# A change to a kernel

A Trainium2 kernel in Tile. Each change is traced through the code before it is run; then its result is given, and at the end why.

## The inputs

From the reference program:

~~~python
D_MODEL = 1024
BATCH = 1
SEQ = 512
DEPTH = 1
MLA_HEADS = 8
MLA_Q_LORA = 256
MLA_KV_LORA = 128
MLA_NOPE = 64
MLA_ROPE = 32
MLA_V = 64
MLA_QK = MLA_NOPE + MLA_ROPE
MLA_WIDTH = MLA_HEADS * MLA_V
ROPE_THETA = 10000.0
FOX_HEADS = 8
FOX_HEAD_DIM = 64
FOX_WIDTH = FOX_HEADS * FOX_HEAD_DIM
Q_BLOCK = 128
IN_SPLIT_SIZES = (MLA_Q_LORA, MLA_KV_LORA, MLA_ROPE, FOX_WIDTH, FOX_WIDTH, FOX_WIDTH, FOX_HEADS, D_MODEL, D_MODEL)
IN_COLS = MLA_Q_LORA + MLA_KV_LORA + MLA_ROPE + 3 * FOX_WIDTH + FOX_HEADS + 2 * D_MODEL
N_EXPERTS = 64
N_GROUPS = 8
TOPK_GROUPS = 4
TOP_K = 6
D_EXPERT = 256
D_SHARED = 256
ROUTED_SCALE = 2.5
EXPERT_BLOCK = 128
N_MOD = 6
NORM_EPS = 1e-6
NEG_INF = -1e30
HEAD_DIM = 64
H_NSA = 4
H_DIL = 6
H_SB = 6
DIL_PAIRS = ((128, 1), (512, 4), (2048, 16))
N_DIL_GROUPS = len(DIL_PAIRS)
H_PER_DIL = H_DIL // N_DIL_GROUPS
CMP_LEN = 32
CMP_STRIDE = 16
CMP_HIDDEN = 128
SEL_BLOCK = 64
SEL_TOPK = 16
WIN_NSA = 512
D_FF = 4 * D_MODEL
RMS_EPS = 1e-6
def setup_inputs(seed=0):
    out = dict(first_inputs(seed))
    for name, value in second_inputs(seed + 1).items():
        if name != "x":
            out[name + "_2"] = value
    return out
def setup_inputs(seed=0):
    import zlib
    import numpy as np
    out = dict(_drawn_inputs(seed))
    spreads = {}
    factors = {'g_mix_norm': 3.141,
     'g_q_lat': 8.0,
     'g_kv_lat': 6.682,
     'norm_mix_2': 4.624,
     'norm_mlp_2': 3.387,
     'qk_gain_nsa_2': 8.0,
     'qk_gain_dil_2': 8.0,
     'cmp_pe_2': 2.871}
    for name, (base, spread) in spreads.items():
        noise = np.random.default_rng([zlib.crc32(name.encode()), seed]).standard_normal(out[name].shape)
        drawn = base * np.exp(spread * noise) if base else spread * noise
        out[name] = jnp.asarray(drawn.astype(out[name].dtype))
    for name, factor in factors.items():
        out[name] = (out[name] * factor).astype(out[name].dtype)
    return out
~~~

## The kernel

This version passes the check below. Parts that the changes do not touch are left out, as marked.

~~~python
import math
from contextlib import ExitStack
import numpy as np
import concourse.bass as bass
import concourse.tile as tile
from concourse import mybir
from concourse.bass import ds
from concourse._compat import with_exitstack
F32 = mybir.dt.float32
F32R = mybir.dt.float32r
BF = mybir.dt.bfloat16
I32 = mybir.dt.int32
U32 = mybir.dt.uint32
AF = mybir.ActivationFunctionType
OP = mybir.AluOpType
AX = mybir.AxisListType
T, D, NCH = 512, 1024, 4
KC = D // 128
NEG = -1e30
EPS = 1e-6
def const_table():
    p = np.arange(128)
# ... lines 23 to 44 left out
    def __init__(self, hi, lo):
        self.hi, self.lo = hi, lo
class Kern:
    def __init__(self, ctx, tc, I, out):
        self.ctx, self.tc, self.nc, self.I, self.out = ctx, tc, tc.nc, I, out
        self.keep = ctx.enter_context(tc.tile_pool(name="keep", bufs=1))
        self.wp = ctx.enter_context(tc.tile_pool(name="wp", bufs=1))
        self.ps = ctx.enter_context(tc.tile_pool(name="ps", bufs=1, space=bass.MemoryType.PSUM))
    RAW, HALF = 2048, 1024
    NHI, NLO = 3, 3
    def raw(self, n):
        return self.rp.tile([128, self.RAW], F32, name="raw", bufs=self.nraw)[:, :n]
    def hilo(self, n):
        hi = self.wp.tile([128, self.HALF], F32R, name="whi", bufs=self.NHI)[:, :n]
        lo = self.wp.tile([128, self.HALF], F32R, name="wlo", bufs=self.NLO)[:, :n]
        return hi, lo
    def acc(self, name="acc"):
        return self.ps.tile([128, 512], F32, name=name, tag="acc", bufs=4)
    def sps(self, name="s"):
        return self.ps.tile([128, 512], F32, name=name, tag="s", bufs=2)
    def tps(self, name="t"):
        return self.ps.tile([128, 512], F32, name=name, tag="t", bufs=2)
    def split(self, src, hi, lo):
        self.nc.scalar.activation(hi, src, AF.Copy)
        self.nc.vector.tensor_tensor(lo, src, hi.bitcast(F32), op=OP.subtract)
    def order(self, a, b):
        self.tc.add_manual_dep(b.ins, a.ins.name, mybir.DependencyInfo(
            mybir.DependencyClass.NoSync, mybir.DependencyReason.DATA), reason="order")
    def load_w(self, w, c0, n, k0=0, nk=KC):
        r = self.raw(nk * n).rearrange("p (k n) -> p k n", n=n)
        self.nc.sync.dma_start(r, w.rearrange("(k p) n -> p k n", p=128)[:, k0:k0 + nk, c0:c0 + n])
        return r
    def split_w(self, r):
        _, nk, n = r.shape
        hi, lo = self.hilo(nk * n)
        hi = hi.rearrange("p (k n) -> p k n", n=n)
        lo = lo.rearrange("p (k n) -> p k n", n=n)
        self.split(r, hi, lo)
        return Split(hi, lo)
    def mm3(self, out, lh, ll, rh, rl, start, stop):
        mm = self.nc.tensor.matmul
        mm(out, lh, rh, start=start, stop=False)
        mm(out, lh, rl, start=False, stop=False)
        mm(out, ll, rh, start=False, stop=stop)
    def stream(self, w, c0, n, nk=KC, k0=0):
        r = self.load_w(w, c0, n, k0, nk)
        h = min(nk, self.HALF // n)
        parts = [self.split_w(r[:, j:j + h]) for j in range(0, nk, h)]
        class B:
            def hi(_, k, s):
                return parts[k // h].hi[:, k % h, s]
            def lo(_, k, s):
                return parts[k // h].lo[:, k % h, s]
        return B()
    def proj(self, out, wb, s, act, nk=KC, k0=0, nk_total=None):
        tot = nk_total or nk
        for k in range(nk):
            self.mm3(out, wb.hi(k, s), wb.lo(k, s), act.hi[:, k0 + k, :], act.lo[:, k0 + k, :],
                     start=(k0 + k == 0), stop=(k0 + k == tot - 1))
    def rowcast(self, dst, src_row):
        self.nc.sync.dma_start(dst, src_row.to_broadcast(dst.shape))
    def consts(self):
        nc, keep, I = self.nc, self.keep, self.I
        self.cst = keep.tile([128, 8], F32, name="cst")
        nc.sync.dma_start(self.cst, I["cst"][:, :8])
        with self.tc.tile_pool(name="cs", bufs=1) as tp:
            jp = tp.tile([128, 128], I32, name="jp")
            nc.gpsimd.iota(jp, pattern=[[1, 128]], base=0, channel_multiplier=-1)
            self.ident = keep.tile([128, 128], F32, name="ident")
            nc.vector.tensor_scalar(self.ident, jp[:, :128], 0.0, None, op0=OP.is_equal)
            self.identb = keep.tile([128, 128], BF, name="identb")
            nc.vector.tensor_copy(self.identb, self.ident)
            self.cmask = keep.tile([128, 128], BF, name="cmask")
            nc.vector.tensor_scalar(self.cmask, jp[:, :128], 0.0, NEG, op0=OP.is_gt, op1=OP.mult)
            self.before = keep.tile([128, 128], BF, name="before")
            nc.vector.tensor_scalar(self.before, jp[:, :128], 0.0, None, op0=OP.is_gt)
            self.onesb = keep.tile([128, 128], BF, name="onesb")
            nc.vector.memset(self.onesb, 1.0)
            self.ones = keep.tile([128, 128], F32, name="ones")
            nc.vector.memset(self.ones, 1.0)
        self.eps = keep.tile([128, 1], F32, name="eps")
        nc.vector.memset(self.eps, EPS)
        rows = self.keep.tile([96, 128], F32, name="rows")
        nc.vector.memset(rows, 0.0)
        self.col0 = {}
        at = 0
# ... lines 131 to 137 left out
        self.cols = keep.tile([128, 96], F32, name="cols")
        nc.vector.tensor_copy(self.cols, pc[:, :96])
        self.cond = keep.tile([128, 8], F32, name="cond")
        self.act_last = nc.scalar.activation(self.cond, self.cols[:, :8], AF.Silu)
    def col(self, name, j):
        return self.cols[:, self.col0[name] + j:self.col0[name] + j + 1]
    def mod_first(self, pool, between):
        nc, I = self.nc, self.I
        condb = pool.tile([128, KC, 32], F32, name="condb", tag="w2k", bufs=4)
        nc.vector.tensor_copy(condb, self.cond[:, :, None].to_broadcast([128, KC, 32]))
        row = pool.tile([1, 2048], F32, name="brow", tag="o3")
# ... lines 149 to 160 left out
        sm = pool.tile([128, 512], F32, name="msm", tag="w2k", bufs=4)
# ... lines 162 to 165 left out
        mc = pool.tile([128, 4, 4], F32, name="mc")
# ... lines 167 to 169 left out
        nc, I = self.nc, self.I
# ... lines 171 to 188 left out
    def rsqrt(self, y, ms, t):
        v = self.nc.vector
        v.tensor_scalar(y.bitcast(I32), ms.bitcast(I32), -0.5, 1597463007.0, op0=OP.mult, op1=OP.add)
        v.tensor_scalar(ms, ms, -0.5, None, op0=OP.mult)
        for _ in range(3):
            v.tensor_tensor(t, y, y, op=OP.mult)
            v.tensor_tensor(t, t, ms, op=OP.mult)
            v.scalar_tensor_tensor(y, t, 1.5, y, op0=OP.add, op1=OP.mult)
    def rstd(self, srcs, st, scr, width=D, after=None):
        nc, n = self.nc, len(srcs)
        for j, src in enumerate(srcs):
            d = nc.scalar.activation(scr(j), src, AF.Square, accum_out=st[:, j:j + 1])
            if after is not None:
                self.order(after, d)
        ms = st[:, 0:n]
        nc.vector.tensor_scalar(ms, ms, 1.0 / width, EPS, op0=OP.mult, op1=OP.add)
        self.rsqrt(st[:, 2 * n:3 * n], ms, st[:, n:2 * n])
        return [st[:, 2 * n + j:2 * n + j + 1] for j in range(n)]
    def softmax_p(self, wk, s_ps, n):
        nc = self.nc
        st = wk.tile([128, 4], F32, name="st", tag="st", bufs=12)
        nc.vector.tensor_reduce(st[:, 1:2], s_ps[:, :n], axis=AX.X, op=OP.max, negate=True)
        P = wk.tile([128, 512], F32, name="P", tag="P", bufs=4)
        nc.scalar.activation(P[:, :n], s_ps[:, :n], AF.Exp, bias=st[:, 1:2], accum_out=st[:, 2:3])
        nc.vector.reciprocal(st[:, 3:4], st[:, 2:3])
        return P, st
    def to_pt(self, P, PT, i):
        nc = self.nc
        t = self.tps()
        for kb in range(i + 1):
            nc.tensor.transpose(t[:, kb * 128:(kb + 1) * 128], P[:, kb * 128:(kb + 1) * 128], self.ident)
        dst = PT[:, :i + 1, i * 128:(i + 1) * 128]
        src = t[:, :(i + 1) * 128].rearrange("p (k q) -> p k q", q=128)
        nc.scalar.activation(dst, src, AF.Copy)
    def causal_pair(self, wk, qs, ks, vs, o):
        nc = self.nc
        PTs = []
        for hs in range(2):
            PT = wk.tile([128, 4, 512], F32, name="PT", tag="PT", bufs=2)
# ... lines 228 to 242 left out
    def rope_pos(self, pool):
        self.pos = pool.tile([128, 512], I32, name="ri", tag="w2k", bufs=4)
        self.rowcast(self.pos, self.I["positions"])
    def rope_tables(self, pool):
        nc, pi = self.nc, self.pos
        tab = pool.tile([128, 4, 512], F32, name="rope", tag="o2")
# ... lines 249 to 257 left out
        for name, off in (("cos", 0.25), ("sin", 0.0)):
            kk = pool.tile([128, 512], F32, name="kk", tag="w2k", bufs=4)
# ... lines 260 to 274 left out
    def phase_a(self):
        nc, tc, I = self.nc, self.tc, self.I
        self.modd = tc.dram_tile([4, D], F32, name="modd")
        right = ExitStack()
        self.rp, self.nraw = right.enter_context(tc.tile_pool(name="ar", bufs=1, side="right")), 3
        hp = right.enter_context(tc.tile_pool(name="ah", bufs=1, side="right"))
        hT = Split(hp.tile([128, KC, T], F32R, name="hh", tag="hh"), hp.tile([128, KC, T], F32R, name="hl", tag="hl"))
        att = ExitStack()
        ap = att.enter_context(tc.tile_pool(name="aa", bufs=1, side="right"))
        def unit(name, dt=F32):
            return ap.tile([128, 2, 512], dt, name=name, tag="u4", bufs=12)
        def w2k(name):
            return ap.tile([128, 512], F32, name=name, tag="w2k", bufs=4)
# ... lines 288 to 296 left out
        NL = 424
        wr = w.rearrange("(k p) n -> p k n", p=128)
        lraw, lws = [], {}
        def lat_load(h):
            r = ap.tile([128, 4, NL], F32, name="lraw", tag="PT", bufs=2)
            nc.sync.dma_start(r[:, :, 0:416], wr[:, 4 * h:4 * h + 4, 0:416])
            nc.sync.dma_start(r[:, :, 416:424], wr[:, 4 * h:4 * h + 4, 1952:1960])
            lraw.append(r)
        def lat_w(j):
            if j not in lws:
                lws[j] = self.split_w(lraw[j // 2][:, 2 * (j % 2):2 * (j % 2) + 2])
            return lws[j]
        mc = self.mod_first(ap, lambda: (lat_load(0), lat_w(0), lat_w(1)))
        lat_load(1)
        st = ap.tile([128, 12], F32, name="xst")
# ... lines 312 to 316 left out
        scc = ap.tile([128, KC], F32, name="scc")
        nc.vector.scalar_tensor_tensor(scc, mc[:, 8:16], 1.0, self.cols[:, g0:g0 + KC], op0=OP.add, op1=OP.mult)
        for k in range(KC):
            t = (self.tps, self.sps)[k % 2]()
            for i in range(NCH):
                d = nc.tensor.transpose(t[:, i * 128:(i + 1) * 128], xs[i][:, k * 128:(k + 1) * 128], self.ident)
                self.order(self.mod_last, d)
            f = w2k("hf")
            if k % 2:
                nc.scalar.activation(f, t, AF.Identity, scale=scc[:, k:k + 1], bias=mc[:, k:k + 1])
            else:
                nc.vector.tensor_scalar(f, t, scc[:, k:k + 1], mc[:, k:k + 1], op0=OP.mult, op1=OP.add)
            self.split(f, hT.hi[:, k, :], hT.lo[:, k, :])
        ql = ap.tile([128, 4, T], F32R, name="ql", tag="o0")
        kl = ap.tile([128, 4, T], F32R, name="kl", tag="o1")
# ... lines 332 to 342 left out
            def __getitem__(_, i):
                return lts[i[1] // 2][i[0], i[1] % 2, i[2]]
        lat = Lat()
        ls = ap.tile([128, 24], F32, name="ls")
# ... lines 347 to 352 left out
        bf = ap.tile([128, 8], F32, name="bf")
        self.rowcast(bf, I["b_forget"])
        lf = ap.tile([128, 4, 8], F32, name="lf")
        for c in range(NCH):
            nc.vector.tensor_scalar(lat[:, c, 0:256], ps[c][:, 0:256], ls[:, 16 + c:17 + c], None, op0=OP.mult)
            nc.scalar.activation(lat[:, c, 256:384], ps[c][:, 256:384], AF.Copy, scale=ls[:, 20 + c:21 + c])
            nc.scalar.activation(lat[:, c, 384:416], ps[c][:, 384:416], AF.Copy)
            nc.vector.tensor_tensor(lf[:, c, :], ps[c][:, 416:424], bf, op=OP.add)
        for j, (o, jo, gn, gj) in enumerate(((qlat, 0, "g_q_lat", 0), (qlat, 1, "g_q_lat", 1), (kvlat, 0, "g_kv_lat", 0))):
# ... lines 362 to 364 left out
            f = ap.tile([128, 512], F32, name="lf_", tag="w2k", bufs=4)
# ... lines 366 to 370 left out
        t12 = ap.tile([64, 512], F32, name="t12", tag="w2k", bufs=4)
        nc.vector.tensor_tensor(t12[0:32], t[:32], cos[0:32], op=OP.mult)
        nc.vector.tensor_tensor(t12[32:64], t[:32], sin[0:32], op=OP.mult)
        sel = ap.tile([64, 96], F32, name="sel")
# ... lines 375 to 380 left out
        fb = ap.tile([128, 4, 512], F32, name="fb", tag="o3")
# ... lines 382 to 386 left out
        def forget():
            z = ap.tile([128, 4, 8], F32, name="z")
            e = ap.tile([128, 4, 8], F32, name="ze")
            nc.scalar.activation(e, lf, AF.Abs)
            nc.scalar.activation(e, e, AF.Exp, scale=-1.0)
            nc.scalar.activation(e, e, AF.Ln, bias=1.0)
            nc.vector.scalar_tensor_tensor(z, lf, 0.0, e, op0=OP.min, op1=OP.subtract)
            pF = self.tps()
# ... lines 395 to 398 left out
            nc.scalar.activation(Fp, pF[:8], AF.Copy)
            nc.scalar.activation(Fn, pF[:8], AF.Copy, scale=-1.0)
            return Fp, Fn
        jp = ap.tile([128, 512], I32, name="jp", tag="w2k", bufs=4)
        nc.gpsimd.iota(jp, pattern=[[1, 512]], base=0, channel_multiplier=-1)
        ucat = w2k("ucat")
        nc.vector.tensor_scalar(ucat, jp, 0.0, None, op0=OP.is_ge)
        Fp, Fn = forget()
        fqt, fkt, fvt = [], [], []
        def fox_qk(g, parts=(0, 1)):
            for tl, base, F, row in [((fqt, 416, Fp, 64), (fkt, 928, Fn, 65))[j] for j in parts]:
                wb = self.stream(w, base + g * 256, 256)
                for j in range(2):
# ... lines 412 to 418 left out
                    sc = 0.125 if tl is fqt else 1.0
                    nc.scalar.activation(t[0:64, 0, :], p[0:64], AF.Copy, scale=sc)
                    nc.scalar.activation(t[0:64, 1, :], p[64:128], AF.Copy, scale=sc)
        fox_qk(0, (0,))
        wq = self.load_w(I["w_q_up"][0], 0, 768, 0, 2)
# ... lines 424 to 443 left out
        for pr in range(4):
# ... lines 445 to 453 left out
            for u in range(2):
# ... lines 455 to 457 left out
                for k in range(2):
                    s = slice(h * 96, (h + 1) * 96)
                    self.mm3(p[:96], wqs[k].hi[:, s], wqs[k].lo[:, s], qlat.hi[:, k, :], qlat.lo[:, k, :],
                             k == 0, k == 1)
                nc.scalar.activation(qt[0:64, u, :], p[0:64], AF.Copy, scale=msc)
                t2 = ap.tile([96, 512], F32, name="t2", tag="w2k", bufs=4)
                nc.vector.tensor_tensor(t2[64:96], px[j * 32:(j + 1) * 32], sin[j * 32:(j + 1) * 32], op=OP.mult)
# ... lines 465 to 484 left out
        om = Split(ap.tile([128, 4, T], F32R, name="omh", tag="o0"), ap.tile([128, 4, T], F32R, name="oml", tag="o1"))
        of = Split(ap.tile([128, 4, T], F32R, name="ofh", tag="o2"), ap.tile([128, 4, T], F32R, name="ofl", tag="o3"))
        def heads_of(qt, kt, vt, pr, n, o):
            self.causal_pair(ap, [qt[pr][:n, u, :] for u in range(2)], [kt[pr][:n, u, :] for u in range(2)],
                             [lambda kb, j=pr % 2 * 2 + u: vt[pr // 2][:, kb, j * 64:(j + 1) * 64] for u in range(2)],
                             Split(o.hi[:, pr, :], o.lo[:, pr, :]))
        def mla_pair(pr):
            heads_of(q_t, k_t, v_t, pr, 96, om)
        def fox_v(g):
            wb = self.stream(w, 1440 + g * 256, 256)
            fv = unit("fv").rearrange("p a (b n) -> p (a b) n", n=256)
            fvt.append(fv)
            for c in range(NCH):
                p = self.acc()
                cc = slice(c * 128, (c + 1) * 128)
                for k in range(KC):
                    self.mm3(p[:, :256], hT.hi[:, k, cc], hT.lo[:, k, cc], wb.hi(k, ar), wb.lo(k, ar),
                             k == 0, k == KC - 1)
                nc.scalar.activation(fv[:, c, :], p[:, :256], AF.Copy)
        def fox_pair(pr):
            heads_of(fqt, fkt, fvt, pr, 66, of)
        gt = []
        def gates(b):
            t = unit("gt")
            gt.append(t)
            wb = self.stream(w, 1960 + b * 256, 256)
            for j in range(2):
                p = self.acc()
                self.proj(p, wb, slice(j * 128, (j + 1) * 128), hT)
                nc.scalar.activation(t[:, j, :], p, AF.Tanh, scale=0.5)
        mods = []
        for j in range(2, 6):
            acc = []
            def first(q, j=j, acc=acc):
                if not acc:
                    acc.extend(self.mod_steps(j, ap.tile([128, D], F32, name="macc")))
                acc[q]()
            mods += [lambda q=q, f=first: f(q) for q in range(4)]
        def mod_some(n):
            for _ in range(n):
                mods.pop(0)()
# ... lines 526 to 555 left out
        mg = Split(hp.tile([128, KC, T], F32R, name="mgh", tag="hh"), hp.tile([128, KC, T], F32R, name="mgl", tag="hl"))
        for b in range(4):
            wa = self.stream(I["w_o_mla"][0], b * 256, 256, nk=4)
            wf = self.stream(I["w_o_fox"][0], b * 256, 256, nk=4)
            for j in range(2):
# ... lines 561 to 565 left out
                f = ap.tile([128, 512], F32, name="mf", tag="w2k", bufs=4)
                f2 = ap.tile([128, 512], F32, name="mf2", tag="w2k", bufs=4)
                nc.vector.scalar_tensor_tensor(f, gt[m // 2][:, m % 2, :], 1.0, pa, op0=OP.add, op1=OP.mult)
                nc.vector.scalar_tensor_tensor(f2, gt[4 + m // 2][:, m % 2, :], 1.0, pf, op0=OP.add, op1=OP.mult)
                nc.vector.tensor_tensor(f, f, f2, op=OP.add)
                nc.scalar.activation(mg.hi[:, m, :], f, AF.Copy, scale=0.5)
                nc.vector.scalar_tensor_tensor(mg.lo[:, m, :], f, 0.5, mg.hi[:, m, :].bitcast(F32),
                                               op0=OP.mult, op1=OP.subtract)
# ... lines 574 to 576 left out
        with tc.tile_pool(name="wo", bufs=1, side="right") as wo:
            mgate = wo.tile([128, D], F32, name="mgate")
            for half in range(2):
# ... lines 580 to 595 left out
                for c in range(2):
                    for n in range(2):
                        s = slice(n * 512, (n + 1) * 512)
                        f = wo.tile([128, 512], F32, name="of", bufs=2)
# ... lines 600 to 603 left out
    def open_mid(self):
        self.mid = self.ctx.enter_context(self.tc.tile_pool(name="mid", bufs=1))
        self.xres = self.mid.tile([128, NCH, D], F32, name="xres")
        self.mods = ExitStack()
        mp = self.mods.enter_context(self.tc.tile_pool(name="mods", bufs=1))
        self.gff = mp.tile([128, D], F32, name="gff")
        self.shf = mp.tile([128, D], F32, name="shf")
        self.af = mp.tile([128, D], F32, name="af")
    def ffn_mod(self, pool):
        g = pool.tile([128, D], F32, name="gfn")
        self.rowcast(g, self.I["g_ffn_norm"])
        self.rowcast(self.af, self.modd[2:3, :])
        self.rowcast(self.shf, self.modd[1:2, :])
        self.rowcast(self.gff, self.modd[3:4, :])
        self.nc.vector.scalar_tensor_tensor(self.af, self.af, 1.0, g, op0=OP.add, op1=OP.mult)
    NBR = 9
    AHEAD = 2
    def expert_loads(self, e, dyn=False):
        nc, I = self.nc, self.I
# ... lines 623 to 628 left out
        tiles = []
# ... lines 630 to 639 left out
    def slot_info(self, cols, ne, base, pay, out):
        nc, ep = self.nc, self.ep
        pi = self.sps("pi")
        for j in range(ne):
            oh = ep.tile([128, NCH, 128], BF, name="oh", bufs=2)
# ... lines 645 to 650 left out
        t = ep.tile([128, 8, 8], F32, name="sli", bufs=2)
        nc.vector.tensor_copy(t[:, :ne, 0:7], v)
        t = t[:, :ne]
        a = ep.tile([128, 8, 3], F32, name="slj", bufs=2)[:, :ne]
# ... lines 655 to 661 left out
    def gather(self, xg, tok):
        return self.nc.gpsimd.indirect_dma_start(
            out=xg, out_offset=None, in_=self.h2d, in_offset=bass.IndirectOffsetOnAxis(ap=tok, axis=0),
            bounds_check=T - 1, oob_is_err=False)
    def expert_in(self, ws, xg):
        nc, ep = self.nc, self.ep
        xT = Split(ep.tile([128, KC, 128], F32R, name="xth", bufs=2), ep.tile([128, KC, 128], F32R, name="xtl", bufs=2))
# ... lines 669 to 681 left out
        hs = ep.tile([128, 256], F32, name="hs", bufs=2)
# ... lines 683 to 685 left out
    def expert_out(self, hs, ws, row, gate):
# ... lines 687 to 690 left out
        hT = ep.tile([128, 2, 128], F32, name="hT", bufs=2)
        nc.vector.tensor_copy(hT, t[:, :256].rearrange("p (j n) -> p j n", j=2))
        y = ep.tile([128, D], F32, name="y", bufs=2)
        for n in range(2):
# ... lines 695 to 699 left out
            else:
                nc.scalar.activation(y[:, :512], p, AF.Copy, scale=gate)
        return nc.gpsimd.indirect_dma_start(
            out=self.yd, out_offset=bass.IndirectOffsetOnAxis(ap=row, axis=0), in_=y, in_offset=None,
            bounds_check=T * 6 - 1, oob_is_err=False)
    def phase_b(self):
        nc, tc, I = self.nc, self.tc, self.I
        xr = self.xres
        E = 64
        bwx = ExitStack()
        self.rp, self.nraw = bwx.enter_context(tc.tile_pool(name="bw", bufs=1)), self.NBR
        loads = {e: self.expert_loads(e) for e in range(self.AHEAD)}
        rt = bwx.enter_context(tc.tile_pool(name="rt", bufs=1))
# ... lines 713 to 715 left out
        hp = hd.enter_context(tc.tile_pool(name="bh", bufs=1, side="right"))
        hT = Split(hp.tile([128, KC, T], F32R, name="h2h"), hp.tile([128, KC, T], F32R, name="h2l"))
        for i in range(NCH):
            st = hp.tile([128, 3], F32, name="st2", bufs=2)
            h2 = hp.tile([128, D], F32, name="h2", tag="h2", bufs=2)
            scr = hp.tile([128, D], F32, name="scr2", tag="scr", bufs=1)
# ... lines 722 to 735 left out
        lg = hp.tile([64, 512], F32, name="lg")
# ... lines 737 to 740 left out
        sco = hp.tile([128, NCH, E], F32, name="sco")
        nc.scalar.activation(sco, pt[:, :256].rearrange("p (c e) -> p c e", c=NCH), AF.Sigmoid)
        br = hp.tile([128, E], F32, name="br")
        self.rowcast(br, I["b_router"])
        cho = hp.tile([128, NCH, E], F32, name="cho")
        nc.vector.tensor_tensor(cho, sco, br[:, None, :].to_broadcast([128, NCH, E]), op=OP.add)
        it = hp.tile([128, 64], I32, name="it")
        nc.gpsimd.iota(it, pattern=[[1, 64]], base=0, channel_multiplier=0)
        i64 = hp.tile([128, 64], F32, name="i64")
        nc.vector.tensor_copy(i64, it)
        g8 = hp.tile([128, NCH, 8, 8], F32, name="g8")
# ... lines 752 to 754 left out
        gs = hp.tile([128, NCH, 8], F32, name="gs")
        nc.vector.tensor_tensor(gs, g8[:, :, :, 0], g8[:, :, :, 1], op=OP.add)
        gm = hp.tile([128, NCH, 8], F32, name="gm")
        gi = hp.tile([128, NCH, 8], U32, name="gi")
        gif = hp.tile([128, NCH, 8], F32, name="gif")
# ... lines 760 to 763 left out
        gk = hp.tile([128, NCH, 8], F32, name="gk")
        g1 = hp.tile([128, NCH, 8], F32, name="g1")
# ... lines 766 to 776 left out
        em = hp.tile([128, NCH, 8], F32, name="em")
        ei = hp.tile([128, NCH, 8], U32, name="ei")
        eif = hp.tile([128, NCH, 8], F32, name="eif")
# ... lines 780 to 783 left out
        M = hp.tile([128, NCH, E], F32, name="M")
        kx = hp.tile([128, NCH, E], F32, name="kx")
        o = hp.tile([128, NCH, E], F32, name="o1", bufs=2)
# ... lines 787 to 789 left out
        for j in range(1, 6):
            o = hp.tile([128, NCH, E], F32, name="o1", bufs=2)
# ... lines 792 to 795 left out
        sm = hp.tile([128, NCH, 2], F32, name="sm")
# ... lines 797 to 800 left out
        Mb = hp.tile([128, NCH, E], BF, name="Mb")
# ... lines 802 to 808 left out
        posm = rt.tile([128, NCH, E], F32, name="posm")
# ... lines 810 to 815 left out
        cnt = rt.tile([1, E + 1], I32, name="cnt")
        nc.vector.tensor_copy(cnt[:, :E], pc[0:1, :E])
        nc.vector.tensor_reduce(cnt[:, E:E + 1], pc[0:1, :E], axis=AX.X, op=OP.max)
        pay = rt.tile([128, NCH, E, 7], BF, name="pay")
        ip = hp.tile([128, 1], I32, name="ip")
        nc.gpsimd.iota(ip, pattern=[[0, 1]], base=0, channel_multiplier=1)
        ipf = hp.tile([128, 1], F32, name="ipf")
# ... lines 823 to 833 left out
        for b in range(4):
            ib_ = hp.tile([128, 128], I32, name="iob", bufs=2)
            nc.gpsimd.iota(ib_, pattern=[[1, 128]], base=128 * b, channel_multiplier=0)
            t = rt.tile([128, 128], BF if b == 0 else F32, name=f"iota{b}")
# ... lines 838 to 840 left out
        hs = Split(hp.tile([128, 2, T], F32R, name="shh"), hp.tile([128, 2, T], F32R, name="shl"))
        sgs = []
        for j in range(2):
            p = self.acc()
            self.proj(p, wg, slice(j * 128, (j + 1) * 128), hT)
            sg = hp.tile([128, 512], F32, name="sg", tag="h2", bufs=2)
# ... lines 847 to 855 left out
        for n in range(2):
            wd = self.stream(I["w_sh_down"][0], n * 512, 512, nk=2)
            s = slice(n * 512, (n + 1) * 512)
            for c in range(NCH):
# ... lines 860 to 863 left out
                f = hp.tile([128, 512], F32, name="shf", tag="scr", bufs=1)
# ... lines 865 to 868 left out
        self.ep = ep = ex.enter_context(tc.tile_pool(name="be", bufs=1, side="right"))
        xgs = []
        for j in range(3):
            t = ep.tile([128, D], F32, name=f"xg{j}")
            nc.vector.memset(t, 0.0)
            xgs.append(t)
        tok = ep.tile([128, E], I32, name="tok")
        row = ep.tile([128, E], I32, name="row")
        gate = ep.tile([128, E], F32, name="gate")
        scat = []
        def info(b):
            s = slice(b * 8, (b + 1) * 8)
            self.slot_info(lambda j: posm[:, :, b * 8 + j], 8, 0, lambda j, c: pay[:, c, b * 8 + j, :],
                           (tok[:, s], row[:, s], gate[:, s]))
        def out(e, hs):
            d = self.expert_out(hs, loads.pop(e), row[:, e:e + 1], gate[:, e:e + 1])
            for o in scat:
                tc.declare_no_dep(d.ins, o.ins, reason="rows of the buffer are unique")
            scat.append(d)
# ... lines 888 to 903 left out
        with tc.If(mx > 128):
            with tc.For_i(0, E) as e:
                c4 = ep.tile([128, NCH], F32, name="c4")
                nc.vector.tensor_copy(c4, posm[:, :, ds(e, 1)].rearrange("p c o -> p (c o)"))
                p4 = ep.tile([128, NCH, 7], BF, name="p4")
                nc.vector.tensor_copy(p4, pay[:, :, ds(e, 1), :].rearrange("p c o f -> p (c o) f"))
                ne = nc.values_load(cnt[0:1, ds(e, 1)], min_val=0, max_val=T)
                for b in range(1, NCH):
                    with tc.If(ne > 128 * b):
                        ws = self.expert_loads(e, dyn=True)
                        o1 = ep.tile([128, 1], I32, name="o_tok")
                        o2 = ep.tile([128, 1], I32, name="o_row")
                        o3 = ep.tile([128, 1], F32, name="o_gate")
# ... lines 917 to 921 left out
        with tc.tile_pool(name="cb", bufs=1) as cp:
            gfin = cp.tile([128, D], F32, name="gfin")
            self.rowcast(gfin, I["g_final"].rearrange("(o d) -> o d", o=1))
            yv = self.yd.rearrange("(t k) d -> t k d", k=6)
            for i in range(NCH):
                yt = cp.tile([128, 6, D], F32, name="yt", bufs=2)
# ... lines 928 to 934 left out
                st = cp.tile([128, 3], F32, name="st3", bufs=2)
# ... lines 936 to 938 left out
    def norm_chunk(self, pool, i, gname, hT, after=None):
# ... lines 940 to 942 left out
        xn = pool.tile([128, D], F32, name="xn", tag="xn", bufs=2)
        st = pool.tile([128, 3], F32, name="nst", bufs=2)
        rs = self.rstd([x], st, lambda j: xn, after=after)[0]
        nc.vector.tensor_scalar(xn, x, rs, None, op0=OP.mult)
        for h in range(2):
# ... lines 948 to 951 left out
            f = pool.tile([128, 4, 128], F32, name="nf", tag="nf", bufs=2)
            nc.vector.tensor_tensor(f, t.rearrange("p (k n) -> p k n", k=4),
                                    self.cols[:, g0 + 4 * h:g0 + 4 * h + 4, None].to_broadcast([128, 4, 128]),
                                    op=OP.mult)
            sl = (slice(None), slice(4 * h, 4 * h + 4), slice(i * 128, (i + 1) * 128))
            self.split(f, hT.hi[sl], hT.lo[sl])
    def qk_norm(self, pool, p, gcol, dst):
        nc = self.nc
        n = p.shape[-1]
        sq = pool.tile([128, 512], F32, name="qsq", tag="w2k", bufs=3)[:, :n]
        nc.scalar.activation(sq, p, AF.Square)
        tot = self.tps()
        nc.tensor.matmul(tot[:, :n], self.bd, sq, start=True, stop=True)
        r = pool.tile([128, 512], F32, name="qr", tag="w2k", bufs=3)[:, :n]
        nc.scalar.activation(r, tot[:, :n], AF.Ln, bias=self.eps, scale=1.0 / 64)
        nc.scalar.activation(r, r, AF.Exp, scale=-0.5)
        t = pool.tile([128, 512], F32, name="qt", tag="w2k", bufs=3)[:, :n]
        nc.vector.tensor_tensor(t, r, r, op=OP.mult)
        nc.vector.scalar_tensor_tensor(t, tot[:, :n], -0.5 / 64, t, op0=OP.mult, op1=OP.mult)
        nc.vector.scalar_tensor_tensor(r, t, 1.5, r, op0=OP.add, op1=OP.mult)
        for u in range(2):
            if dst[u] is None:
                continue
            s = slice(u * 64, (u + 1) * 64)
            nc.vector.scalar_tensor_tensor(dst[u], p[s], gcol[u][s], r[s], op0=OP.mult, op1=OP.mult)
    def phase_c(self):
        nc, tc, I = self.nc, self.tc, self.I
        ar = slice(0, None)
        xr = self.xres
        rx = ExitStack()
        self.rp, self.nraw = rx.enter_context(tc.tile_pool(name="cr", bufs=1)), 3
        right = ExitStack()
        hp = right.enter_context(tc.tile_pool(name="chp", bufs=1, side="right"))
        hT = Split(hp.tile([128, KC, T], F32R, name="c_hh", tag="hh"), hp.tile([128, KC, T], F32R, name="c_hl", tag="hl"))
        cat = hp.tile([128, 6, T], F32, name="cat")
# ... lines 987 to 989 left out
        with tc.tile_pool(name="cn", bufs=1, side="right") as np_:
# ... lines 991 to 993 left out
        ap = att.enter_context(tc.tile_pool(name="ca", bufs=1, side="right"))
        cst = I["cst"][:, 8:8 + 22 * 512].rearrange("p (a n) -> p a n", a=22)
        def w2k(name, dt=F32):
            return ap.tile([128, 512], dt, name=name, tag="w2k", bufs=3)
        def unit(name):
            return ap.tile([128, 2, 512], F32, name=name, tag="u4", bufs=6)
        bd = self.bd = ap.tile([128, 128], F32, name="bd")
# ... lines 1001 to 1003 left out
        g = ap.tile([128, 6], F32, name="gains")
# ... lines 1005 to 1007 left out
        gq = ap.tile([128, 2], F32, name="gq")
        nc.vector.tensor_scalar(gq[:, 0:1], g[:, 0:1], 0.125, None, op0=OP.mult)
        nc.vector.tensor_scalar(gq[:, 1:2], g[:, 4:5], 0.125, None, op0=OP.mult)
        gk = ap.tile([128, 1], F32, name="gk")
# ... lines 1012 to 1014 left out
        for j in range(3):
            f = w2k("mkf")
            nc.sync.dma_start(f, cst[:, 13 + j, :])
            m = ap.tile([128, 512], BF, name=f"mk{j}")
            nc.vector.tensor_copy(m, f)
            mk.append(m)
        cm = ap.tile([128, 4, 31], F32, name="cm")
        nc.sync.dma_start(cm, I["cst"][:, 8 + 22 * 512:].rearrange("p (c n) -> p c n", c=4))
        cmb = ap.tile([128, 124], BF, name="cmb")
        nc.vector.tensor_scalar(cmb, cm.rearrange("p c n -> p (c n)"), -1.0, -NEG, op0=OP.add, op1=OP.mult)
        smask = ap.tile([128, 128], BF, name="smask")
        nc.vector.tensor_scalar(smask, self.before, -1.0, -NEG, op0=OP.add, op1=OP.mult)
        ntri = ap.tile([128, 128], F32R, name="ntri")
        nc.vector.tensor_scalar(ntri, self.before, -1.0, None, op0=OP.add)
        nones = ap.tile([128, 128], F32R, name="nones")
        nc.vector.tensor_scalar(nones, self.ones, -1.0, None, op0=OP.mult)
        def aug(t, rows):
            nc.sync.dma_start(t[64:66], rows)
        def nsa_q():
            qa = []
            wb = self.stream(w, 0, 256)
            for j in range(2):
                t = unit("qa")
                aug(t, cst[0:2, 6 + 2 * j:8 + 2 * j, :])
                p = self.acc()
                self.proj(p, wb, slice(j * 128, (j + 1) * 128), hT)
                self.qk_norm(ap, p, [gq[:, 0:1]] * 2, [t[0:64, u, :] for u in range(2)])
                qa.append(t)
            return qa
        def nsa_kv():
            N = 396
            kvt = ap.tile([128, 4, 128], F32, name="kvt")
            kvc = w2k("kvc").rearrange("p (c n) -> p c n", c=4)
            ksw = w2k("ksw").rearrange("p (c n) -> p c n", c=4)
            gt = ap.tile([128, 4, 12], F32, name="gt")
            raws = [self.load_w(w, 256, N, 4 * h, 4) for h in range(2)]
            ps = [self.acc() for _ in range(NCH)]
            for q in range(4):
                wb = self.split_w(raws[q // 2][:, 2 * (q % 2):2 * (q % 2) + 2])
                for k in range(2):
                    kk = 2 * q + k
                    for c in range(NCH):
                        cc = slice(c * 128, (c + 1) * 128)
                        self.mm3(ps[c][:, :N], hT.hi[:, kk, cc], hT.lo[:, kk, cc], wb.hi[:, k], wb.lo[:, k],
                                 kk == 0, kk == KC - 1)
            for c in range(NCH):
                nc.scalar.activation(kvc[:, c], ps[c][:, 0:128], AF.Copy)
                p4 = ps[c][:, 128:384].rearrange("p (s v d) -> p v s d", s=2, v=2)
                nc.vector.tensor_copy(ksw[:, c].rearrange("p (s d) -> p s d", s=2), p4[:, 0])
                nc.scalar.activation(kvt[:, c, 0:128].rearrange("p (s d) -> p s d", s=2), p4[:, 1], AF.Copy)
                nc.vector.tensor_scalar(gt[:, c, :], ps[c][:, 384:396], -80.0, None, op0=OP.max)
            nc.scalar.activation(gt, gt, AF.Exp, scale=-1.0)
            nc.vector.tensor_scalar(gt, gt, 1.0, None, op0=OP.add)
            nc.vector.reciprocal(gt, gt)
            ks = unit("ks")
            for j in range(2):
                nc.sync.dma_start(ks[64:66, j, :], cst[0:2, 10, :])
            t = self.tps()
            for c in range(NCH):
                nc.tensor.transpose(t[:, c * 128:(c + 1) * 128], ksw[:, c], self.ident)
            self.qk_norm(ap, t, [gk, gk], [ks[0:64, u, :] for u in range(2)])
            return kvc, kvt, gt, ks
        def nsa_cmp(kvc):
            w1 = []
            for c in range(2):
                t = ap.tile([128, 16, 128], F32, name="w1", tag="PT", bufs=2)
                nc.sync.dma_start(t, I["cmp_w1_2"][0, c].rearrange("(a p) h -> p a h", p=128))
                w1.append(t)
            misc = ap.tile([128, 512], F32, name="misc", tag="w2k", bufs=3)
            w2 = misc[:, 0:128].rearrange("p (c d) -> p c d", c=2)
            nc.sync.dma_start(w2, I["cmp_w2_2"][0].rearrange("c h d -> h c d"))
            per = misc[0:32, 128:256]
            nc.sync.dma_start(per, I["cmp_pe_2"][0].rearrange("c (a l) d -> (c a) (l d)", l=2))
            t = self.tps()
            nc.tensor.transpose(t[:, :32], per, self.ident[:32, :32])
            pe = misc[:, 256:288].rearrange("p (c a) -> p c a", c=2)
            nc.vector.tensor_copy(pe, t[:, :32].rearrange("p (c a) -> p c a", c=2))
            t = self.tps()
            for c in range(NCH):
                nc.tensor.transpose(t[:, c * 128:(c + 1) * 128], kvc[:, c], self.ident)
            raws = [ap.tile([128, 512], F32, name="craw", tag="P", bufs=4)[:, :496].rearrange("p (a n) -> p a n", a=16)
                    for _ in range(2)]
            for c in range(2):
                raw = raws[c]
# ... lines 1099 to 1106 left out
            for c in range(2):
                for a in range(16):
                    nc.tensor.matmul(ph[:, c * 31:(c + 1) * 31], w1[c][:, a, :], raws[c][:, a, :],
                                     start=(a == 0 and c == 0), stop=(a == 15), skip_group_check=True)
            hid, tg = misc[:, 288:350], misc[:, 352:414]
            nc.vector.tensor_copy(hid, ph[:, :62])
            nc.scalar.activation(tg, ph[:, :62], AF.Square)
            nc.vector.tensor_scalar(tg, tg, 0.044715, 1.0, op0=OP.mult, op1=OP.add)
            nc.vector.tensor_tensor(tg, tg, hid, op=OP.mult)
            nc.vector.tensor_scalar(tg, tg, -50.0, None, op0=OP.max)
            nc.scalar.activation(tg, tg, AF.Exp, scale=-2.0 * math.sqrt(2.0 / math.pi))
            nc.vector.tensor_scalar(tg, tg, 1.0, None, op0=OP.add)
            nc.vector.reciprocal(tg, tg)
            nc.vector.tensor_tensor(hid, hid, tg, op=OP.mult)
            kc = ap.tile([128, 32], F32, name="kc")
            vc = ap.tile([31, 64], F32, name="vc")
            p = self.acc()
            nc.tensor.matmul(p[:64, :31], w2[:, 0, :], hid[:, 0:31], start=True, stop=True)
            kf = misc[:, 416:447]
            nc.vector.memset(kf, 0.0)
            nc.vector.tensor_copy(kf[0:64], p[:64, :31])
# ... lines 1128 to 1133 left out
        def block_proj(c0, b, fin):
            wb = self.stream(w, c0 + 256 * b, 256)
            for j in range(2):
                p = self.acc()
                self.proj(p, wb, slice(j * 128, (j + 1) * 128), hT)
                fin(2 * b + j, p)
        dl = [None] * 6
        def dil_fin(j, p):
            t = dl[j] = unit("dqk")
            if j < 3:
                aug(t, cst[0:2, 2 * j:2 * j + 2, :])
            else:
                for u in range(2):
                    nc.sync.dma_start(t[64:66, u, :], cst[0:2, 10, :])
            gc = gq[:, 1:2] if j < 3 else g[:, 5:6]
            self.qk_norm(ap, p, [gc, gc], [t[0:64, u, :] for u in range(2)])
        sb = [None] * 6
        def sb_fin(j, p):
            t = sb[j] = ap.tile([128, 512], F32, name=f"sqk{j}")
            nc.scalar.activation(t, p, AF.Copy, scale=0.125 if j < 3 else 1.0)
        def v_proj(c0, name):
            vt = ap.tile([128, 4, 384], F32, name=name)
# ... lines 1156 to 1167 left out
        def nsa_pair(pr, qt, ks, kvt, gt, kc, vc):
# ... lines 1169 to 1179 left out
            P = ap.tile([128, 512], F32, name="Pc", tag="P", bufs=4)
            P3 = P[:, :248].rearrange("p (a n) -> p a n", n=31)
            st = ap.tile([128, 3, 8], F32, name="cst", bufs=2)
# ... lines 1183 to 1194 left out
            for u in range(2):
# ... lines 1196 to 1199 left out
                pc = ap.tile([31, 512], F32, name="PTc", tag="PTd", bufs=3)
                nc.vector.tensor_copy(pc, t[:31])
                nc.tensor.matmul(po[u * 64:(u + 1) * 64], vc, pc, start=True, stop=False)
            for src in range(2):
                PTs = []
                for u in range(2):
                    PT = ap.tile([128, 4, 512], F32, name="PT", tag="PT", bufs=2)
# ... lines 1207 to 1221 left out
        def dil_all(vt):
            po = self.acc("po")
            for u in range(2):
                rows = slice(u * 64, (u + 1) * 64)
                for i in range(NCH):
                    n = (i + 1) * 128
                    st = ap.tile([128, 16], F32, name="dst", bufs=2)
                    Ps = []
                    for gr in range(3):
# ... lines 1231 to 1237 left out
                        P = ap.tile([128, 512], F32, name="P", tag="P", bufs=4)
                        nc.scalar.activation(P[:, :m], s[:, :m], AF.Exp, bias=st[:, gr:gr + 1],
                                             accum_out=st[:, 3 + gr:4 + gr])
                        Ps.append((P, k0, m))
                    nc.vector.tensor_reduce(st[:, 6:7], st[:, 0:3], axis=AX.X, op=OP.min)
                    nc.scalar.activation(st[:, 7:10], st[:, 0:3], AF.Exp, scale=-1.0, bias=st[:, 6:7])
                    nc.vector.tensor_tensor(st[:, 10:13], st[:, 7:10], st[:, 3:6], op=OP.mult)
                    nc.vector.tensor_reduce(st[:, 13:14], st[:, 10:13], axis=AX.X, op=OP.add)
                    nc.vector.reciprocal(st[:, 14:15], st[:, 13:14])
                    first = True
                    for gr in range(3):
# ... lines 1249 to 1254 left out
                        PT = ap.tile([128, 4, 128], F32, name="PTd", tag="PTd", bufs=3)
# ... lines 1256 to 1263 left out
        def sb_pair(pr, vt):
# ... lines 1265 to 1267 left out
            A = [self.sps("sbA") for _ in range(2)]
            B = [self.tps("sbB") for _ in range(2)]
            C = [self.acc("sbC") for _ in range(2)]
            def at(u, kb):
                return ((A[u], 0), (B[u], 0), (C[u], 0), (B[u], 384))[kb]
            def score(u, kb, start):
                t, c0 = at(u, kb)
                n = 512 - kb * 128
                rows = slice(u * 64, (u + 1) * 64)
                mm(t[:, c0:c0 + n], tk[rows, kb * 128:(kb + 1) * 128], tq[rows, kb * 128:], start=start, stop=False,
                   skip_group_check=True)
                mm(t[:, c0:c0 + 128], self.identb, smask, start=False, stop=True, skip_group_check=True)
# ... lines 1280 to 1285 left out
            pt = [ap.tile([128, 4, 512], F32R, name="sp", tag="PT", bufs=2) for _ in range(2)]
            pc = ap.tile([128, 2, 512], F32R, name="spc")
            for u in range(2):
                for kb, t, n in ((1, B[u], 512), (2, C[u], 256), (0, A[u], 512)):
                    t = t[:, :n]
                    e = ap.tile([128, 512], F32, name="sbe", tag="P", bufs=4)[:, :n]
                    nc.scalar.activation(e, t, AF.Abs)
                    nc.scalar.activation(e, e, AF.Exp, scale=-1.0)
                    nc.scalar.activation(e, e, AF.Ln, bias=1.0)
                    nc.vector.scalar_tensor_tensor(e, t, 0.0, e, op0=OP.max, op1=OP.add)
                    c2 = slice(256 * u, 256 * u + 256)
# ... lines 1297 to 1299 left out
            def part(u, kb, j):
                h = sp[u, 1 if kb == 3 else kb]
                c0 = at(u, kb)[1]
                return (h.hi, h.lo)[j][:, c0:c0 + 512 - kb * 128]
            def after(u, kb):
                t, c0 = at(u, kb)
                for k2 in range(kb + 1, NCH):
                    o = c0 + (k2 - kb) * 128
                    for j in range(2):
                        mm(t[:, o:o + 512 - k2 * 128], nones, part(u, k2, j), start=False, stop=False,
                           skip_group_check=True)
            def tri(t, h):
                for j, x in enumerate((h.hi, h.lo)):
                    mm(t, ntri, x, start=False, stop=(j == 1), skip_group_check=True)
            def weights(t):
                n = t.shape[-1]
                a = ap.tile([128, 512], F32, name="sba", tag="PTd", bufs=3)[:, :n]
                nc.scalar.activation(a, t, AF.Exp)
                return a
            def out(a, u, kb, start, stop):
                c0 = at(u, kb)[1]
                mm(po[u * 64:(u + 1) * 64, kb * 128:], vt[:, kb, (2 * pr + u) * 64:(2 * pr + u + 1) * 64],
                   a[:, c0:c0 + 512 - kb * 128], start=start, stop=stop, skip_group_check=True)
# ... lines 1323 to 1336 left out
            nc.scalar.activation(cat[:, 3 + pr, :], po, AF.Copy)
        kvc, kvt, gt, ks = nsa_kv()
        qa = nsa_q()
        kc, vc = nsa_cmp(kvc)
        block_proj(1804, 0, sb_fin)
        block_proj(1804, 1, sb_fin)
# ... lines 1343 to 1373 left out
        mT = Split(hp.tile([128, KC, T], F32R, name="m_hh", tag="hh"), hp.tile([128, KC, T], F32R, name="m_hl", tag="hl"))
        nr = ExitStack()
        np_ = nr.enter_context(tc.tile_pool(name="mn", bufs=1, side="right"))
        co = Split(np_.tile([128, 6, T], F32R, name="cath"), np_.tile([128, 6, T], F32R, name="catl"))
# ... lines 1378 to 1383 left out
        up = uh.enter_context(tc.tile_pool(name="mu", bufs=1, side="right"))
        for half in range(2):
            u = Split(up.tile([128, 16, T], F32R, name="uh", bufs=1), up.tile([128, 16, T], F32R, name="ul", bufs=1))
            for b in range(8):
                wb = self.stream(I["w_up_2"][0], half * 2048 + b * 256, 256)
                for j in range(2):
                    p = self.acc()
                    self.proj(p, wb, slice(j * 128, (j + 1) * 128), mT)
                    f = up.tile([128, 512], F32, name="mr", bufs=2)
# ... lines 1393 to 1413 left out
    def store_x(self):
        for i in range(NCH):
            self.nc.sync.dma_start(self.out[0, i * 128:(i + 1) * 128, :], self.xres[:, i, :])
@with_exitstack
def block_kernel(ctx, tc, I, out, phases="A"):
    K = Kern(ctx, tc, I, out)
# ... lines 1420 to 1422 left out
    else:
# ... lines 1424 to 1428 left out
        if "B" in phases:
            with tc.tile_pool(name="xx", bufs=1) as xp:
                K.rp, K.nraw = xp, 2
                K.modd = tc.dram_tile([4, D], F32, name="modd")
                for j in range(2, 6):
                    for f in K.mod_steps(j, xp.tile([128, D], F32, name="macc")):
# ... lines 1435 to 1444 left out
_INS = ['x', 'c', 'positions', 'w_mod', 'b_mod', 'g_mix_norm', 'w_in', 'b_forget', 'g_q_lat', 'w_q_up', 'g_kv_lat',
# ... lines 1446 to 1448 left out
def kernel(**inputs):
# ... lines 1450 to 1453 left out
    arrays, I = {}, {}
    for name in _INS + ['cst']:
        a = _np.ascontiguousarray(inputs[name]) if name != 'cst' else const_table()
        arrays[f"in_{name}_dram"] = a
        I[name] = nc.dram_tensor(f"in_{name}_dram", a.shape, mybir.dt.from_np(a.dtype), kind="ExternalInput").ap()
    out = nc.dram_tensor("out_0_dram", (1, T, D), F32, kind="ExternalOutput").ap()
# ... lines 1460 to 1464 left out
~~~

## The check

Each version is built for the chip and then run in the instruction-level simulator with its race detector on. The run must end, and the outputs must be finite and agree with the reference within bounds. A version can fail by a data race, a semaphore race, a deadlock, NaN or inf, wrong values, a read of memory that it has not written, or a refusal by the build. The simulator fills memory that was never written with NaN and refuses most reads of bytes that still belong to an earlier tile. Tile gives a tile its slot at its first write; tiles of one tag take their slots in the order in which the code first writes them, while other ready work may be reordered; a deadlock over slots is found when the kernel is built.

## Change 1, to the kernel above

~~~diff
--- before.py
+++ after.py
@@ -967,7 +967,8 @@
         nc.scalar.activation(r, r, AF.Exp, scale=-0.5)
         t = pool.tile([128, 512], F32, name="qt", tag="w2k", bufs=3)[:, :n]
         nc.vector.tensor_tensor(t, r, r, op=OP.mult)
-        nc.vector.scalar_tensor_tensor(t, tot[:, :n], -0.5 / 64, t, op0=OP.mult, op1=OP.mult)
+        nc.scalar.activation(sq, tot[:, :n], AF.Identity, bias=self.eps, scale=1.0 / 64)
+        nc.vector.scalar_tensor_tensor(t, sq, -0.5, t, op0=OP.mult, op1=OP.mult)
         nc.vector.scalar_tensor_tensor(r, t, 1.5, r, op0=OP.add, op1=OP.mult)
         for u in range(2):
             if dst[u] is None:
~~~

### Trace

1. The diff has one hunk, in `qk_norm`. It removes the Vector instruction that read `tot[:, :n]` from PSUM with scalar -0.5/64. It adds a ScalarE `activation(sq, tot[:, :n], AF.Identity, bias=self.eps, scale=1.0/64)`, writing the tile `sq` (tag "w2k", bufs=3) a second time. It then adds a Vector `scalar_tensor_tensor(t, sq, -0.5, t, mult, mult)`. No new tile, tag, shape or semaphore appears.

2. Slots of tag "w2k". `sq`, `r` and `t` are allocated in each call of `qk_norm`, and their `pool.tile` calls give the tag `bufs=3`. First writes come in the order `sq` (Square), `r` (Ln), `t` (r*r). Before the change, `sq` was last read by `nc.tensor.matmul(tot[:, :n], self.bd, sq, ...)`, so its slot could be released there. Now `sq` lives until the new Vector read. Does any first write inside the call need the slot of this call's `sq`?

3. Count with slots 0, 1, 2, all free at entry: `sq` takes 0, `r` takes 1, `t` takes 2. Three tiles are live together and three slots exist. No fourth w2k tile is first written between the Square and the last use of `sq`. So a call fits exactly if no outside w2k tile stays live across it.

4. Which callers hold a w2k tile across `qk_norm`? In `nsa_kv`, `kvc = w2k("kvc").rearrange(...)` and `ksw = w2k("ksw").rearrange(...)` are both w2k, from the same pool `ap` and the default-sized tag. Both are first written in the loop over `c`: `nc.scalar.activation(kvc[:, c], ps[c][:, 0:128], AF.Copy)` and `nc.vector.tensor_copy(ksw[:, c]...)`. `ksw` is last read by the transposes into `t`, before `self.qk_norm(ap, t, [gk, gk], ...)`. `kvc` is returned and read in `nsa_cmp(kvc)` by `nc.tensor.transpose(t[:, c * 128:(c + 1) * 128], kvc[:, c], self.ident)`, after the call.

5. Run this by hand. `kvc` holds slot 0 and `ksw` slot 1. In the call, `sq` takes slot 2. The Square reads `p`, which is the transposed `t`, so `ksw` is already used up and slot 1 is released. `r` takes slot 1. `t` then needs a slot: slot 0 holds `kvc` until `nsa_cmp`, slot 1 holds `r` until the final multiplies, and slot 2 holds `sq`.

6. Before the change, slot 2 came free after the `tot` matmul, which precedes the Ln, so `t` could take it. After it, `sq` is released only by `scalar_tensor_tensor(t, sq, -0.5, t, ...)`. That instruction reads and rewrites `t`, so it depends on `tensor_tensor(t, r, r)`, which is the first write of `t` and waits for the slot. That is a cycle: `t` waits for `sq`, and `sq` waits for `t`.

7. Can `kvc` be released earlier by reordering? The main sequence is `kvc, kvt, gt, ks = nsa_kv()`, `qa = nsa_q()`, `kc, vc = nsa_cmp(kvc)`. Its reader in `nsa_cmp` is a transpose into `t = self.tps()`. Before it, `misc` is a w2k tile, first written by the `w2` DMA, and tag order puts that write after `t` of `qk_norm` and of both `nsa_q` calls. The transposes of `kvc` need a tps slot (tag "t", bufs=2), and the preceding `tps` tile holds `per`, which lives in `misc`. PSUM tiles of one tag are also first written in code order, so the `kvc` transposes come after the `per` transpose, which waits for `misc`, which waits behind the blocked `t`. Thus `kvc` cannot leave early.

8. Could `r` leave? It is last read by the `dst[u]` multiplies, which follow `t`. No exit there. The two calls in `nsa_q` also run with `kvc` live, and would block likewise.

9. Other properties of the added lines. ScalarE may read PSUM and write SBUF; `self.eps` is [128,1] fp32, written by a memset in `consts`. Identity computes tot/64+eps, and then -0.5*(tot/64+eps)*r² agrees with a Newton step for that argument, slightly more exact than the old form. Both Vector inputs are SBUF tiles at partition 0, so the Trainium skill's different-quadrant hazard does not arise. The second write of `sq` after the matmul's read is a tracked dependency. Values would hold.

10. Weighing: the slot cycle in steps 5 to 7 is certain on every schedule, since three w2k slots must hold `kvc`, `sq`, `r` and `t`. The left-out lines among 1001 to 1014 and 1343 to 1373 cannot add slots to `bufs=3`. Nothing else competes as an earlier fault. The forecast is a deadlock over slots, found when the kernel is built.

Verdict before the run: it deadlocks (chance of passing: 4 in 100).

### Result

The version deadlocked.

~~~text
DeadlockException: Deadlock detected!
Tile qt_11203 (needed by I-11204, InstTensorTensor from kernel.py::969) is waiting for a slot of tag 'w2k' of pool 'ca' (bufs=3); all of that tag's slots are held by kvc_11046, qr_11200, qsq_11196.
Tile whi_11462 (needed by I-11464, InstActivation from kernel.py::68) is waiting for a slot of tag 'whi' (without tag= or offset=, a tile's tag is its name) of pool 'wp' (bufs=3); all of that tag's slots are held by whi_11394, whi_11398, whi_11458.
Tile raw_12046 (needed by I-12047, InstDMACopy from kernel.py::75) is waiting for a slot of tag 'raw' (without tag= or offset=, a tile's tag is its name) of pool 'cr' (bufs=3); all of that tag's slots are held by raw_11456, raw_11801, raw_11859.
Tile dqk_12554 (needed by I-12555, InstDMACopy from kernel.py::1148) is waiting for a slot of tag 'u4' of pool 'ca' (bufs=6); all of that tag's slots are held by dqk_12421, dqk_12462, dqk_12513, ks_11188, qa_11220, qa_11261.
If the tiles on a line above must be live at the same time, raise bufs= for their tag or give some of them another tag.
  line 1461, in kernel: with tile.TileContext(nc) as tc:
~~~

## Trying a fix

Steps 5 to 7 found this fault: qt_11203, first written at line 969, wants a w2k slot of pool 'ca', whose bufs=3 are held by kvc_11046, qr_11200 and qsq_11196. The repair must hold tot/64+eps without a fourth live tile, so `t` itself takes it.

~~~diff
--- before.py
+++ after.py
@@ -967,7 +967,7 @@
         nc.scalar.activation(r, r, AF.Exp, scale=-0.5)
         t = pool.tile([128, 512], F32, name="qt", tag="w2k", bufs=3)[:, :n]
-        nc.vector.tensor_tensor(t, r, r, op=OP.mult)
-        nc.scalar.activation(sq, tot[:, :n], AF.Identity, bias=self.eps, scale=1.0 / 64)
-        nc.vector.scalar_tensor_tensor(t, sq, -0.5, t, op0=OP.mult, op1=OP.mult)
+        nc.scalar.activation(t, tot[:, :n], AF.Identity, bias=self.eps, scale=1.0 / 64)
+        nc.vector.scalar_tensor_tensor(t, t, -0.5, r, op0=OP.mult, op1=OP.mult)
+        nc.vector.tensor_tensor(t, t, r, op=OP.mult)
         nc.vector.scalar_tensor_tensor(r, t, 1.5, r, op0=OP.add, op1=OP.mult)
         for u in range(2):
~~~

The matmul into `tot` is again the last use of `sq`, so `t` can take its slot while `kvc` and `r` keep the other two. First writes still come as `sq`, `r`, `t`. The product -0.5*(tot/64+eps)*r*r is only rounded in another order. The remaining risk is that `t` is now first written on ScalarE, possibly before the Exp, which changes the schedule; no tile is added, so it weighs little. Chance of passing: 95 in 100.

The patched version passed the check.

The run confirms that three `w2k` slots suffice when `t` takes the Identity result, and that the values stay in bounds; the patched version was not run on a chip. The patch cures the fault for the check and keeps the ScalarE Identity and the Newton step. It gives up the second use of `sq` and the product `r*r` formed independently of the Identity. `kvc` still holds a slot across the calls, so `w2k` has no spare there.

## Why change 1 failed

A pool tile keeps its slot until its last use, and a later tile of that tag cannot be first written while all slots are held; the slot holders in the message show this rule at work. Before the change, the matmul into `tot` was the last reader of `sq`, and it needs nothing from `t`. The slot was therefore free before the first write of `t`, even with `kvc` held by the caller. After the change the last reader of `sq` is `scalar_tensor_tensor(t, sq, -0.5, t, ...)`, which also reads `t`; it must follow the first write of `t`, and that write waits for a slot. The `whi`, `raw` and `dqk` lines are likely knock-on waits, as they went away with the patch.

On a chip. The build stops while the instructions are being ordered, so no program exists and nothing reaches a chip.

The trace in hindsight. The forecast was right: steps 5 and 6 decided it, and the run of the patched version bears them out. Step 10's count holds. Step 4's "default-sized tag" is loose, since the code gives `tag="w2k", bufs=3`. Step 7 is a needed part, because an early release of `kvc` would give `t` a slot; the message shows that `kvc` stays held but not why. On step 9's value claim: the patched version, with the same formula multiplied in another order, passed. The left-out lines did not bear on the outcome.

To carry over. When a change adds a later use of a pool tile, count the tiles of its tag that are live at each first write of that tag before the new use, including tiles a caller holds across the helper. If all slots are held, the write only waits where some holder's last use can come before it; it deadlocks where every holder's last use must come after it.
